# A change to a kernel

A Trainium2 kernel in Tile. Each change is traced through the code before it is run; then its result is given, and at the end why.

## The inputs

From the reference program:

~~~python
D_MODEL = 1024
BATCH = 1
SEQ = 1024
DEPTH = 1
N_ATTN_HEADS = 8
HEAD_DIM = 64
ATTN_WIDTH = N_ATTN_HEADS * HEAD_DIM
CONV_GROUPS = 8
CONV_WIDTH = 512
CONV_K = 3
D_FF = 4 * D_MODEL
PLE_DIM = 256
Q_BLOCK = 128
EPS = 1e-6
SPLIT_SIZES = (ATTN_WIDTH, ATTN_WIDTH, ATTN_WIDTH, CONV_WIDTH, CONV_WIDTH, CONV_WIDTH, D_MODEL, D_MODEL)
SPLIT_POINTS = tuple(int(v) for v in np.cumsum(SPLIT_SIZES)[:-1])
D_IN = sum(SPLIT_SIZES)
DEPTH_2 = 2
N_MEM = 256
BLOCK_Q = 128
MIX_WIDTH = D_MODEL
MEM_WIDTH = D_MODEL // 4
MAIN_WIDTH = MIX_WIDTH - MEM_WIDTH
MEM_HEADS = 4
MEM_DIM = MEM_WIDTH // MEM_HEADS
MLA_V = 64
MLA_HEADS = MAIN_WIDTH // MLA_V
MLA_NOPE = 64
MLA_ROPE = 32
MLA_QK = MLA_NOPE + MLA_ROPE
Q_LORA = 384
KV_LORA = 256
ROPE_THETA = 10000.0
MAX_POS_OFFSET = 4096
FOX_DIM = 64
FOX_HEADS = MAIN_WIDTH // FOX_DIM
N_A = (DEPTH_2 + 1) // 2
N_B = DEPTH_2 // 2
A_IN = Q_LORA + KV_LORA + MLA_ROPE + MEM_WIDTH + MIX_WIDTH
_drawn_inputs = setup_inputs
def setup_inputs(seed=0):
    out = dict(first_inputs(seed))
    for name, value in second_inputs(seed + 1).items():
        if name != "x":
            out[name + "_2"] = value
    return out
def setup_inputs(seed=0):
    import zlib
    import numpy as np
    out = dict(_drawn_inputs(seed))
    spreads = {}
    factors = {'g_ple': 8.0,
     'norm_pre_2': 5.145,
     'norm_post_2': 7.744,
     'mem_norm_2': 8.0,
     'q_norm_a_2': 8.0,
     'kv_norm_a_2': 8.0}
    for name, (base, spread) in spreads.items():
        noise = np.random.default_rng([zlib.crc32(name.encode()), seed]).standard_normal(out[name].shape)
        drawn = base * np.exp(spread * noise) if base else spread * noise
        out[name] = __import__('jax').numpy.asarray(drawn.astype(out[name].dtype))
    for name, factor in factors.items():
        out[name] = (out[name] * factor).astype(out[name].dtype)
    return out
~~~

## The kernel

This version passes the check below. Parts that the changes do not touch are left out, as marked.

~~~python
import math
from contextlib import ExitStack
import concourse.bass as bass
import concourse.tile as tile
from concourse import mybir
from concourse._compat import with_exitstack
F32 = mybir.dt.float32
F32R = mybir.dt.float32r
BF16 = mybir.dt.bfloat16
I32 = mybir.dt.int32
AF = mybir.ActivationFunctionType
ALU = mybir.AluOpType
AX = mybir.AxisListType
PSUM = bass.MemoryType.PSUM
DRAM = bass.MemoryType.DRAM
P = 128
S = 1024
D = 1024
H = 512
NT = S // P
EPS = 1e-6
NEG = -1e30
TWO_PI = 2.0 * math.pi
class Net:
    def __init__(self, ctx, tc, a):
        self.tc, self.nc, self.a = tc, tc.nc, a
        nc = self.nc
        self.const = ctx.enter_context(tc.tile_pool(name="const", bufs=1))
        self.w = ctx.enter_context(tc.tile_pool(name="w", bufs=2))
        self.wx, self.wn = None, 0
        self.sm = ctx.enter_context(tc.tile_pool(name="sm", bufs=6))
        self.dram = ctx.enter_context(tc.tile_pool(name="dram", bufs=1, space=DRAM))
        c = self.const
        self.ident = c.tile([P, P], F32, name="ident")
# ... lines 35 to 37 left out
        self.identb = c.tile([P, P], BF16, name="identb")
        nc.vector.tensor_copy(out=self.identb, in_=self.ident)
        self.mask_lt = c.tile([P, P], BF16, name="mask_lt")
        self.mask(self.mask_lt, ALU.is_gt)
        self.eps = c.tile([P, 1], F32, name="eps")
        nc.vector.memset(self.eps, EPS)
        self.use_sqrt = True
        self.act_hi = c.tile([P, 8, S], F32R, name="act_hi")
        self.act_lo = c.tile([P, 8, S], F32R, name="act_lo")
        self.xd = self.dram.tile([S, D], F32, name="xd")
    def mask(self, out, keep):
        nc = self.nc
        n = out.shape[-1]
        if n > P:
            nc.vector.memset(out[:, :n - P], 0.0)
        with self.tc.tile_pool(name="mk", bufs=1) as mk:
            m = mk.tile([P, P], F32, name="maskf")
            nc.vector.memset(m, 0.0)
            nc.gpsimd.affine_select(out=m, in_=m, pattern=[[-1, P]], compare_op=keep, fill=NEG, base=0,
                                    channel_multiplier=1)
            nc.vector.tensor_copy(out=out[:, n - P:], in_=m)
    def run(self, stages):
        for s in stages:
            with ExitStack() as st:
                if isinstance(s, tuple):
                    self.dense(st)
                for name in (s if isinstance(s, tuple) else (s,)):
                    getattr(self, name)()
    def dense(self, st):
        self.wx = st.enter_context(self.tc.tile_pool(name="wx", bufs=4))
        st.callback(lambda: setattr(self, "wx", None))
    def split_w(self, src, n, name="w"):
# ... lines 70 to 75 left out
        raw = self.w.tile([P, n], F32, name=f"{name}_raw", tag="wraw")
        nc.sync.dma_start(out=raw, in_=src)
        hi = pool.tile([P, n], F32R, name=f"{name}_hi", tag=f"{tag}_hi")
        lo = pool.tile([P, n], F32R, name=f"{name}_lo", tag=f"{tag}_lo")
# ... lines 80 to 82 left out
    def split(self, hi, lo, src, scale=None):
        nc = self.nc
        if scale is None:
            nc.scalar.activation(out=hi, in_=src, func=AF.Copy)
            nc.vector.tensor_tensor(out=lo, in0=src, in1=hi.bitcast(F32), op=ALU.subtract)
        else:
            nc.scalar.activation(out=hi, in_=src, func=AF.Copy, scale=scale)
            nc.vector.scalar_tensor_tensor(out=lo, in0=src, scalar=scale, in1=hi.bitcast(F32),
                                           op0=ALU.mult, op1=ALU.subtract)
    def mm3(self, out, pairs):
        nc = self.nc
        n = len(pairs)
        for i, ((sh, sl), (mh, ml)) in enumerate(pairs):
            nc.tensor.matmul(out, lhsT=sh, rhs=mh, start=(i == 0), stop=False)
            nc.tensor.matmul(out, lhsT=sh, rhs=ml, start=False, stop=False)
            nc.tensor.matmul(out, lhsT=sl, rhs=mh, start=False, stop=(i == n - 1))
    def proj_T(self, out, w, wcol, act, kts, half, a0=0):
        lo_, hi_ = half * H, half * H + H
        self.mm3(out, [((w[0][:, wcol(k)], w[1][:, wcol(k)]),
                        (act[0][:, a0 + k, lo_:hi_], act[1][:, a0 + k, lo_:hi_])) for k in range(kts)])
    def bcast(self, pool, src, n, name, tag=None):
        t = pool.tile([P, n], F32, name=name, tag=tag or name)
        self.nc.sync.dma_start(out=t, in_=src.broadcast_to([P, n]))
        return t
    def rstd(self, ss, n):
        v = self.nc.vector
        x, y, t, u = (self.sm.tile([P, 1], F32, name=f"rstd_{k}") for k in "xytu")
# ... lines 110 to 119 left out
        for _ in range(2):
# ... lines 121 to 125 left out
    def sumsq(self, src, junk, name="ss"):
        ss = self.sm.tile([P, 1], F32, name=name, bufs=None if name == "ss" else 1)
        self.nc.scalar.activation(out=junk, in_=src, func=AF.Square, accum_out=ss)
        return ss
    def norm(self, x, g, xn):
        r = self.rstd(self.sumsq(x, xn), x.shape[-1])
        self.nc.vector.scalar_tensor_tensor(out=xn, in0=x, scalar=r, in1=g, op0=ALU.mult, op1=ALU.mult)
    def transpose_split(self, xn, pst, t, hi, lo, nk, k0):
        nc = self.nc
        for b in range(0, nk, 4):
            m = min(4, nk - b)
            tp = pst.tile([P, H], F32, name="tp", tag="T")
            for j in range(m):
                nc.tensor.transpose(tp[:, j * P:(j + 1) * P], xn[:, (b + j) * P:(b + j + 1) * P], self.ident)
            v = tp[:, :m * P].rearrange("p (k t) -> p k t", k=m)
            self.split(hi[:, k0 + b:k0 + b + m, t * P:(t + 1) * P], lo[:, k0 + b:k0 + b + m, t * P:(t + 1) * P], v)
    def norm_T(self, x, g, pool, pst, t, hi, lo, bufs=None):
        xn = pool.tile([P, D], F32, name="xn", bufs=bufs)
        self.norm(x, g, xn)
        self.transpose_split(xn, pst, t, hi, lo, 8, 0)
    def attn_item(self, A, it):
        nc = self.nc
        c, off = it["chunk"], it["head"]
        for j in range(4):
            i = 4 * c + j
            nk = it["nk"] or (i + 1) * P
            npad = max(nk, 256)
            p = A["pp"].tile([P, max(256, (i + 1) * P)], F32, name=f"p{i}", tag=f"P{i}", bufs=A["p_bufs"][c])
            added = it["mask"](i, p[:, :nk]) if it["mask"] else None
            if npad <= H and A["sb"][0] and j % 2 == 0:
                s = A["ps_s"].tile([P, H], F32, name="s_ps", tag="S1", bufs=A["sb"][0])
            else:
                s = A["ps_s"].tile([P, S], F32, name="s_ps", tag="S2", bufs=A["sb"][1])
            qs = slice(i * P, (i + 1) * P)
            for k0 in range(0, npad, H):
                k1 = min(npad, k0 + H)
                k1 = max(k1, k0 + 256)
                sl = slice(k0, k1)
                diag = it["kind"] == "stick" and k0 <= i * P < k1
# ... lines 165 to 168 left out
                if diag:
                    nc.tensor.matmul(s[:, i * P:(i + 1) * P], lhsT=self.identb, rhs=self.mask_lt,
                                     start=False, stop=True)
            if it["kind"] == "stick":
                keep = A["tmp"].tile([P, S], F32, name="keep")
                rr = A["tmp"].tile([P, S + 1], F32, name="rr")
                nc.scalar.activation(out=keep[:, :nk], in_=s[:, :nk], func=AF.Sigmoid, scale=-1.0)
                nc.scalar.activation(out=p[:, :nk], in_=s[:, :nk], func=AF.Sigmoid)
                nc.gpsimd.memset(rr[:, nk:nk + 1], 1.0)
                rev = slice(nk - 1, None, -1)
                nc.vector.tensor_tensor_scan(out=rr[:, rev], data0=keep[:, rev], data1=keep[:, rev],
                                             initial=1.0, op0=ALU.mult, op1=ALU.bypass)
                nc.vector.tensor_tensor(out=p[:, :nk], in0=p[:, :nk], in1=rr[:, 1:nk + 1], op=ALU.mult)
            else:
                mx = self.sm.tile([P, 1], F32, name="mx")
                if it["mask"]:
                    nc.vector.tensor_tensor_reduce(out=p[:, :nk], in0=s[:, :nk], in1=added,
                                                   scale=-it["scale"], scalar=-NEG, op0=ALU.add, op1=ALU.min,
                                                   accum_out=mx)
                else:
                    nc.vector.tensor_scalar(out=p[:, :nk], in0=s[:, :nk], scalar1=-it["scale"], scalar2=None,
                                            op0=ALU.mult, op1=ALU.min, accum_out=mx)
                if j == 0:
                    it["sum"] = self.sm.tile([P, 4], F32, name="sums")
                nc.scalar.activation(out=p[:, :nk], in_=p[:, :nk], func=AF.Exp, scale=-1.0, bias=mx,
                                     accum_out=it["sum"][:, j:j + 1])
                if j == 3:
# ... lines 196 to 198 left out
    def row_sums(self, A, it):
        nc = self.nc
        c, b = it["chunk"], it["head"]
        rs = self.sm.tile([P, 4], F32, name="rs")
        nc.vector.reciprocal(out=rs, in_=it["sum"])
        if A["gain"] != 1.0:
            nc.vector.tensor_scalar(out=rs, in0=rs, scalar1=A["gain"], scalar2=None, op0=ALU.mult)
        row = self.dram.tile([1, H], F32, name="row_sums", bufs=4)
        nc.sync.dma_start(out=row.rearrange("o (j p) -> p (o j)", p=P), in_=rs)
        if b == 0:
            it["rows"][c] = A["pp"].tile([P, H], F32, name="rows", tag=f"rows{c}", bufs=1)
        nc.sync.dma_start(out=it["rows"][c][b * 64:(b + 1) * 64, :], in_=row.broadcast_to([64, H]))
    def attn_out(self, A, it):
        nc = self.nc
        c = it["chunk"]
        nkt = 2 if it["nk"] else 4 * c + 4
        o = A["ps_o"].tile([P, H], F32, name="o_ps", tag="O")
        def av(k, q0, ph, pl):
            nc.tensor.matmul(o[:, q0:], lhsT=it["v"](k), rhs=ph[:, q0:], start=(k == 0), stop=False)
            nc.tensor.matmul(o[:, q0:], lhsT=it["v"](k), rhs=pl[:, q0:], start=False, stop=(k == nkt - 1))
        late = []
        for k in range(nkt):
            j0 = 0 if it["nk"] else max(0, k - 4 * c)
            tp = A["ps_t"].tile([P, H], F32, name="tp_at", tag="T")
            for j in range(j0, 4):
                nc.tensor.transpose(tp[:, j * P:(j + 1) * P], it["p"][j][:, k * P:(k + 1) * P], self.ident)
            q0 = j0 * P
            ph = A["pp"].tile([P, H], F32R, name="ph", tag="ph", bufs=3)
            pl = A["pp"].tile([P, H], F32R, name="pl", tag="pl", bufs=3)
            self.split(ph[:, q0:], pl[:, q0:], tp[:, q0:])
            late.append((k, q0, ph, pl))
            if len(late) > 2:
                av(*late.pop(0))
            if k % 2 == 1:
                yield
        for x in late:
            av(*x)
        b = it["head"] % 2
        if b == 0:
            it["opair"][c] = A["pp"].tile([P, H], F32, name="opair", tag=f"opair{c}", bufs=1)
        op = it["opair"][c]
        mine, other = slice(b * 64, b * 64 + 64), slice(64 - b * 64, 128 - b * 64)
        nc.scalar.activation(out=op[mine, :], in_=o[other, :], func=AF.Copy)
        nc.vector.tensor_tensor(out=op[mine, :], in0=o[mine, :], in1=op[mine, :], op=ALU.add)
        if b == 1:
            if it["rows"]:
                nc.gpsimd.tensor_tensor(out=op, in0=op, in1=it["rows"][c], op=ALU.mult)
            it["done"](c, op)
        yield
    def qk_evac(self, ps, half, T, what, scale=None, n=H):
        nc = self.nc
        sl = slice(half * H, half * H + n)
        a, b = slice(0, 64), slice(64, 128)
        def hi(dst, src):
            nc.scalar.activation(out=dst, in_=src, func=AF.Copy, scale=1.0 if scale is None else scale)
        def lo(dst, src, h):
            if scale is None:
                nc.vector.tensor_tensor(out=dst, in0=src, in1=h.bitcast(F32), op=ALU.subtract)
            else:
                nc.vector.scalar_tensor_tensor(out=dst, in0=src, scalar=scale, in1=h.bitcast(F32),
                                               op0=ALU.mult, op1=ALU.subtract)
        if what == "q":
            hi(T["qa"][a, sl], ps[a, :])
            hi(T["qb"][b, sl], ps[b, :])
            lo(T["qa"][b, sl], ps[a, :], T["qa"][a, sl])
            lo(T["qb"][a, sl], ps[b, :], T["qb"][b, sl])
        else:
            hi(T["ka"][a, sl], ps[a, :])
            hi(T["kb"][b, sl], ps[b, :])
            lo(T["kl"][a, sl], ps[a, :], T["ka"][a, sl])
            lo(T["kl"][b, sl], ps[b, :], T["kb"][b, sl])
            nc.sync.dma_start(out=T["ka"][b, sl].bitcast(F32), in_=T["ka"][a, sl].bitcast(F32))
            nc.sync.dma_start(out=T["kb"][a, sl].bitcast(F32), in_=T["kb"][b, sl].bitcast(F32))
    def v_evac(self, A, ps, T, half, n=H):
        nc = self.nc
        vt = A["qk"].tile([P, H], F32, name="vt", tag="vt", bufs=1)
        nc.scalar.activation(out=vt[:, :n], in_=ps, func=AF.Copy)
        m = n // P
        tp = A["ps_t"].tile([P, H], F32, name="tp_v", tag="T")
        for j in range(m):
            nc.tensor.transpose(tp[:, j * P:(j + 1) * P], vt[:, j * P:(j + 1) * P], self.ident)
        src = tp[:, :n].rearrange("p (k h d) -> p k h d", k=m, h=2)
        dst = T["v"][:, half * 4:half * 4 + m]
        for h in range(2):
            self.split(dst[:, :, h, 0, :], dst[:, :, h, 1, :], src[:, :, h, :])
    def ps_proj(self, A):
        if A["early"]:
            A["turn"] = (A["turn"] + 1) % 3
            if A["turn"]:
                return A["ps_s"].tile([P, S], F32, name="ps_m2", tag="S2", bufs=A["sb"][1])[:, :H]
        return A["ps_m"].tile([P, H], F32, name="ps_m", tag=A["tag_m"])
    def pair_tiles(self, A, p, n=S):
        q = A["qk"]
        T = {k: q.tile([P, S], F32R, name=f"{k}_{p}", tag=k) for k in ("qa", "qb", "ka", "kb", "kl")}
        T["v"] = q.tile([P, 8, 2, 2, 64], F32R, name=f"v_{p}", tag="v")
        return T
    def pair_items(self, T, kind, mask, scale, done, extra=None, nk=None):
        items = []
        opair, rows = {}, {}
        for h in range(2):
            x = "qa" if h == 0 else "qb"
# ... lines 300 to 304 left out
            for c in range(2):
                items.append(dict(head=h, chunk=c, kind=kind, mask=masked, scale=scale, nk=nk, qk=ops,
                                  v=(lambda k, h=h: T["v"][:, k, h, :, :].rearrange("p a d -> p (a d)")),
                                  opair=opair, rows=rows, p={}, done=done))
        return items
    def attn_pools(self, st, banks, stick=False):
        tc = self.tc
        A = {"sb": banks[:2], "early": True, "turn": 0, "gain": 1.0, "p_bufs": (1, 1)}
        A["qk"] = st.enter_context(tc.tile_pool(name="qk", bufs=2))
        A["pp"] = st.enter_context(tc.tile_pool(name="pp", bufs=2))
        if stick:
            A["tmp"] = st.enter_context(tc.tile_pool(name="tmp", bufs=1))
        A["ps_s"] = st.enter_context(tc.tile_pool(name="ps_s", bufs=1, space=PSUM))
        A["ps_t"] = st.enter_context(tc.tile_pool(name="ps_t", bufs=banks[2], space=PSUM))
        A["ps_o"] = st.enter_context(tc.tile_pool(name="ps_o", bufs=banks[4], space=PSUM))
        A["ps_m"], A["tag_m"] = A["ps_t"], "T"
        if banks[3]:
            A["ps_m"], A["tag_m"] = st.enter_context(tc.tile_pool(name="ps_m", bufs=banks[3], space=PSUM)), "m"
        return A
    @staticmethod
    def merge(a, na, b, nb):
        ia = ib = 0
        da = db = False
        while not (da and db):
            if not da and (db or ia * nb <= ib * na):
                if next(a, StopIteration) is StopIteration:
                    da = True
                ia += 1
            elif not db:
                if next(b, StopIteration) is StopIteration:
                    db = True
                ib += 1
    def run_pairs(self, A, producers, items_of, extra=None):
        n = len(producers)
        for _ in producers[0][1]():
            pass
        A["early"] = False
        pend = None
        for p in range(n):
            dense = ([producers[p + 1]] if p + 1 < n else []) + (extra[p] if extra else [])
            items = items_of(p)
            if A["p_bufs"][1] > 1:
                items = [items[i] for i in ((0, 2, 1, 3), (1, 3, 0, 2))[p % 2]]
            def chain(gs):
                for _, g in gs:
                    yield from g()
            def attn(last):
                nonlocal pend
                for it in items:
                    g1 = self.attn_item(A, it)
                    g2 = self.attn_out(A, pend) if pend is not None else iter(())
                    per = 1 if pend is None or pend["chunk"] == 0 or pend["nk"] else 2
                    for _ in g1:
                        yield
# ... lines 359 to 364 left out
                if last:
                    for _ in self.attn_out(A, pend):
                        yield
            self.merge(attn(p == n - 1), 24 if items[0]["nk"] else 32, chain(dense), max(1, sum(d[0] for d in dense)))
    def start(self):
        nc, tc, a = self.nc, self.tc, self.a
        self.pp = self.dram.tile([S, D], F32, name="pp")
        with ExitStack() as st:
            one = st.enter_context(tc.tile_pool(name="st1", bufs=1))
            xp = st.enter_context(tc.tile_pool(name="xp", bufs=3))
            psm = st.enter_context(tc.tile_pool(name="pss", bufs=4, space=PSUM))
            pst = st.enter_context(tc.tile_pool(name="pst", bufs=2, space=PSUM))
            xs = []
            for t in range(NT):
                x = one.tile([P, D], F32, name=f"x0_{t}")
                xs.append(x)
            nc.sync.dma_start(out=xs[0], in_=a["x"][0:P, :])
            ph = one.tile([P, 2, S], F32R, name="pT_hi")
            pl = one.tile([P, 2, S], F32R, name="pT_lo")
            wp = []
            for k in range(2):
                raw = xp.tile([P, S], F32, name="p_raw", bufs=1)
# ... lines 387 to 390 left out
            for t in range(NT):
# ... lines 392 to 395 left out
                for n in range(2):
                    sl = slice(n * H, n * H + H)
                    ps = psm.tile([P, H], F32, name="ps_pp")
                    self.mm3(ps, [((ph[:, k, ts], pl[:, k, ts]), (wp[k][0][:, sl], wp[k][1][:, sl]))
                                  for k in range(2)])
                    o = xp.tile([P, H], F32, name="pp_o")
                    nc.scalar.activation(out=o, in_=ps, func=AF.Copy)
                    nc.sync.dma_start(out=self.pp[ts, sl], in_=o)
    def conv(self):
# ... lines 405 to 408 left out
        sT = self.sT = self.dram.tile([8, P, S], F32, name="sT")
        bg = self.bg = self.const.tile([P, 16], F32, name="bg")
        nc.sync.dma_start(out=bg, in_=a["b_gate"])
        wc = self.const.tile([P, 4, 3], F32, name="wc")
        nc.sync.dma_start(out=wc, in_=a["w_conv"])
        with ExitStack() as st:
            cv = st.enter_context(tc.tile_pool(name="cv", bufs=1))
            c2 = st.enter_context(tc.tile_pool(name="c2", bufs=2))
            psm = st.enter_context(tc.tile_pool(name="psm", bufs=6, space=PSUM))
            ch = cv.tile([P, 4, S], F32R, name="ch")
            cl = cv.tile([P, 4, S], F32R, name="cl")
            for m in range(4):
                u = c2.tile([P, S + 2], F32, name="u")
                nc.gpsimd.memset(u[:, 0:2], 0.0)
                cc = c2.tile([P, S], F32, name="cc")
                y = c2.tile([P, S], F32, name="yc")
                for gi in (16, 20, 12):
                    w = self.split_w(a["w_in"][gi + m], 1024)
                    for h in range(2):
                        ps = psm.tile([P, H], F32, name="ps")
# ... lines 429 to 443 left out
            for m in range(8):
                w = self.split_w(a["w_in"][32 + m], 1024)
                w2 = self.split_w(a["w_conv_out"][m], 512)
                s = c2.tile([P, S], F32, name="s_yc")
                for h in range(2):
                    sl = slice(h * H, h * H + H)
                    ps = psm.tile([P, H], F32, name="ps")
                    self.proj_T(ps, w, col, act, 8, h)
                    nc.scalar.activation(out=s[:, sl], in_=ps, func=AF.Sigmoid, bias=bg[:, 8 + m:9 + m])
                    ps2 = psm.tile([P, H], F32, name="ps")
# ... lines 454 to 456 left out
    def stick(self):
# ... lines 458 to 462 left out
        gaT = self.gaT = self.dram.tile([8, P, S], F32, name="gaT")
        oT = self.oT = self.dram.tile([4, 2, P, S], F32, name="oT")
        with ExitStack() as st:
            A = self.attn_pools(st, (0, 2, 2, 1, 1), stick=True)
            Ts = {}
            def produce(p):
                def gen():
                    T = Ts[p] = self.pair_tiles(A, p)
                    for gi, what in ((4, "k"), (8, "v"), (0, "q")):
                        w = self.split_w(a["w_in"][gi + p], 1024)
                        for h in range(2):
                            ps = self.ps_proj(A)
                            self.proj_T(ps, w, col, act, 8, h)
                            if what == "v":
                                self.v_evac(A, ps, T, h)
                            else:
                                self.qk_evac(ps, h, T, what, 0.125 if what == "q" else None)
                            yield
                return gen
            def gate(m):
                def gen():
                    w = self.split_w(a["w_in"][24 + m], 1024)
                    for h in range(2):
                        ps = self.ps_proj(A)
                        self.proj_T(ps, w, col, act, 8, h)
                        s = A["pp"].tile([P, H], F32, name="ga", tag="ga", bufs=1)
                        nc.scalar.activation(out=s, in_=ps, func=AF.Sigmoid, bias=bg[:, m:m + 1])
                        nc.sync.dma_start(out=gaT[m, :, h * H:h * H + H], in_=s)
                        yield
                return gen
            def items_of(p):
                def done(c, op):
                    oh = A["pp"].tile([P, H], F32R, name="oh", tag="oh", bufs=1)
                    ol = op.bitcast(F32R)
                    self.split(oh, ol, op)
                    nc.sync.dma_start(out=oT[p, 0, :, c * H:c * H + H], in_=oh.bitcast(F32))
                    nc.sync.dma_start(out=oT[p, 1, :, c * H:c * H + H], in_=ol.bitcast(F32))
                return self.pair_items(Ts[p], "stick", None, 1.0, done)
            self.run_pairs(A, [(6, produce(p)) for p in range(4)], items_of,
                           [[], [], [(2, gate(0))], [(2, gate(m)) for m in range(1, 6)]])
# ... lines 503 to 505 left out
    def mix(self):
# ... lines 507 to 511 left out
        with ExitStack() as st:
            cv = st.enter_context(tc.tile_pool(name="mxo", bufs=1))
            c2 = st.enter_context(tc.tile_pool(name="mx2", bufs=2))
            psm = st.enter_context(tc.tile_pool(name="psmx", bufs=6, space=PSUM))
            oh = cv.tile([P, 4, S], F32R, name="oh4")
            ol = cv.tile([P, 4, S], F32R, name="ol4")
            w0 = self.split_w(a["w_attn_out"][0], 512)
            for h in range(2):
                sl = slice(h * H, h * H + H)
                for p in range(4):
                    nc.sync.dma_start(out=oh[:, p, sl].bitcast(F32), in_=oT[p, 0, :, sl])
                    nc.sync.dma_start(out=ol[:, p, sl].bitcast(F32), in_=oT[p, 1, :, sl])
            for m in range(8):
                w = self.split_w(a["w_attn_out"][m], 512) if m else w0
                ga = c2.tile([P, S], F32, name="ga_m")
                s = c2.tile([P, S], F32, name="s_m")
                nc.sync.dma_start(out=ga, in_=gaT[m])
                nc.sync.dma_start(out=s, in_=sT[m])
                for h in range(2):
                    sl = slice(h * H, h * H + H)
                    ps = psm.tile([P, H], F32, name="ps_y")
# ... lines 533 to 536 left out
    def out_stage(self, wsrc, gpost, gpre, xsrc, xdst, filler=None):
        nc, tc = self.nc, self.tc
        hi, lo = self.act_hi, self.act_lo
        with ExitStack() as st:
            xp = st.enter_context(tc.tile_pool(name="xpo", bufs=2))
            one = st.enter_context(tc.tile_pool(name="one", bufs=1))
            psm = st.enter_context(tc.tile_pool(name="pso", bufs=6, space=PSUM))
            pst = st.enter_context(tc.tile_pool(name="psto", bufs=2, space=PSUM))
            gp = self.bcast(one, gpost, D, "gpost")
            gn = self.bcast(one, gpre, D, "gpre") if gpre is not None else None
            r0 = one.tile([P, NT, H], F32, name="r0")
            late, s0 = [], {}
            def turn(xn, t):
                self.transpose_split(xn, pst, t, hi, lo, 8, 0)
            for n in range(2):
                ws = [self.split_w(wsrc[n, k], 1024) for k in range(4)]
                half = slice(n * H, n * H + H)
                def mm(r, k, ts):
                    wh, wl = (w[:, (k % 2) * H:(k % 2) * H + H] for w in ws[k // 2])
                    a, b = hi[:, k, ts], lo[:, k, ts]
                    nc.tensor.matmul(r, lhsT=a, rhs=wh, start=(k == 0), stop=False)
                    nc.tensor.matmul(r, lhsT=a, rhs=wl, start=False, stop=False)
                    nc.tensor.matmul(r, lhsT=b, rhs=wh, start=False, stop=(k == 7))
                first = 4 if n == 0 else 1
                rs = {}
                for t0, t1 in [(0, first)] + [(t, t + 1) for t in range(first, NT)]:
                    for t in range(t0, t1):
                        rs[t] = psm.tile([P, H], F32, name="r_o", tag="r")
# ... lines 565 to 567 left out
                    for t in range(t0, t1):
                        ts = slice(t * P, (t + 1) * P)
                        r = rs[t]
                        junk = xp.tile([P, H], BF16, name="junk_o", bufs=1)
# ... lines 572 to 575 left out
                        x = xp.tile([P, D], F32, name="x_o")
                        nc.sync.dma_start(out=x, in_=xsrc[ts, :])
                        r1 = xp.tile([P, H], F32, name="r1")
# ... lines 579 to 587 left out
                        if gn is not None:
                            xn = xp.tile([P, D], F32, name="xn", bufs=4)
# ... lines 590 to 597 left out
    def mlp(self):
# ... lines 599 to 602 left out
        with ExitStack() as st:
            fp = st.enter_context(tc.tile_pool(name="fp", bufs=3))
            f2 = st.enter_context(tc.tile_pool(name="f2", bufs=2))
            fs = {}
            def up_half(j, w, h, psm):
                if h == 0:
                    fs[j] = (fp.tile([P, S], F32R, name="fh"), fp.tile([P, S], F32R, name="fl"))
                ps = psm.tile([P, H], F32, name="ps_f", tag="r")
                self.proj_T(ps, w, col, act, 8, h)
                sl = slice(h * H, h * H + H)
                rl = f2.tile([P, H], F32, name="rl")
                nc.scalar.activation(out=rl, in_=ps, func=AF.Relu)
                nc.vector.tensor_tensor(out=rl, in0=rl, in1=rl, op=ALU.mult)
                self.split(fs[j][0][:, sl], fs[j][1][:, sl], rl)
            def up_w(js):
                return [(j, self.split_w(a["w_up"][j], 1024)) for j in js]
            w01 = []
            def filler(psm):
                w01.extend(up_w([0, 1]))
                for j, w in w01:
                    up_half(j, w, 0, psm)
            self.out_stage(a["w_o"], a["g_post_mix"], a["g_pre_mlp"], a["x"], self.xd, filler)
            self.use_sqrt = False
            ac = st.enter_context(tc.tile_pool(name="acc", bufs=1))
            gl = st.enter_context(tc.tile_pool(name="gl", bufs=2))
            f3 = st.enter_context(tc.tile_pool(name="f3", bufs=2))
            psm = st.enter_context(tc.tile_pool(name="psf", bufs=6, space=PSUM))
            pst = st.enter_context(tc.tile_pool(name="pstf", bufs=2, space=PSUM))
            acc = ac.tile([P, NT, D], F32, name="acc")
            def gain(src):
                g = gl.tile([P, D], F32, name="gain", tag="gain")
                nc.sync.dma_start(out=g, in_=src.broadcast_to([P, D]))
                return g
            def up(js):
                ws = up_w(js)
                for h in range(2):
                    for j, w in ws:
                        up_half(j, w, h, psm)
            gp, gn = gain(a["g_post_mlp"]), gain(a["g_ple"])
            def final(t):
                ts = slice(t * P, (t + 1) * P)
                x = f3.tile([P, D], F32, name="x_f", bufs=1)
                nc.sync.dma_start(out=x, in_=self.xd[ts, :])
                xt = acc[:, t, :]
                xn[t] = f3.tile([P, D], F32, name="xn")
                q = self.rstd(self.sumsq(xt, xn[t]), D)
                nc.vector.scalar_tensor_tensor(out=xt, in0=xt, scalar=q, in1=gp, op0=ALU.mult, op1=ALU.mult)
                nc.gpsimd.tensor_tensor(out=xt, in0=xt, in1=x, op=ALU.add)
                self.norm(xt, gn, xn[t])
            xn = {}
            def turn(t):
                self.transpose_split(xn[t], pst, t, hi, lo, 8, 0)
            def down(js, after=None):
                ws = [self.split_w(a["w_down"][j], 1024) for j in js]
                for t in range(NT):
                    ts = slice(t * P, (t + 1) * P)
                    for n in range(2):
                        sl = slice(n * H, n * H + H)
                        ps = psm.tile([P, H], F32, name="ps_d", tag="r")
# ... lines 662 to 669 left out
            def ple(n, t, ws):
                ts = slice(t * P, (t + 1) * P)
                sl = slice(n * H, n * H + H)
                ps = psm.tile([P, H], F32, name="ps_pg", tag="r")
                self.mm3(ps, [((hi[:, k, ts], lo[:, k, ts]),
                               tuple(w[:, (k % 2) * H:(k % 2) * H + H] for w in ws[k // 2])) for k in range(8)])
                g = f2.tile([P, H], F32, name="g_p", tag="rl")
                pp = f3.tile([P, H], F32, name="pp_t", bufs=1)
                nc.sync.dma_start(out=pp, in_=self.pp[ts, sl])
                nc.scalar.activation(out=g, in_=ps, func=AF.Sigmoid)
                nc.vector.tensor_tensor(out=g, in0=g, in1=pp, op=ALU.mult)
                nc.gpsimd.tensor_tensor(out=acc[:, t, sl], in0=acc[:, t, sl], in1=g, op=ALU.add)
# ... lines 682 to 690 left out
            def after(t):
                final(t)
                if t == 0:
                    wg.extend(self.split_w(a["w_ple_gate"][0, k], 1024) for k in range(4))
                if t > 1:
                    ple(0, t - 2, wg)
                if t > 0:
                    turn(t - 1)
# ... lines 699 to 705 left out
            for t in range(NT):
                ple(1, t, w1)
                nc.sync.dma_start(out=self.xd[t * P:(t + 1) * P, :], in_=acc[:, t, :])
                xn[t] = f3.tile([P, D], F32, name="xn")
# ... lines 710 to 713 left out
            self.gT = self.dram.tile([8, P, S], F32, name="gT_a")
            self.g01 = [self.split_w(a["w_a_gate"][m], 1024) for m in range(2)]
            for m in range(2):
                ps = psm.tile([P, H], F32, name="ps_g", tag="r")
                self.proj_T(ps, self.g01[m], col, act, 8, 0)
                g = f2.tile([P, H], F32, name="g_p", tag="rl")
# ... lines 720 to 722 left out
    def mem_norm(self, one, pst):
        nc, a = self.nc, self.a
        g = self.bcast(one, a["mem_norm_2"], D, "g_mem", "qm_qa")
        self.mT = (one.tile([P, 8, 256], F32R, name="mh"), one.tile([P, 8, 256], F32R, name="ml"))
        for t in range(2):
            x = one.tile([P, D], F32, name="m0", tag="qm_qb")
            nc.sync.dma_start(out=x, in_=a["mem_2"][t * P:(t + 1) * P, :])
            xn = one.tile([P, D], F32, name="xn_m", tag="rope_lo")
            self.norm(x, g, xn)
            self.transpose_split(xn, pst, t, *self.mT, 8, 0)
    def mem(self, psm, pst, two):
        nc, a = self.nc, self.a
        self.mkv = self.dram.tile([2, 2, 5, P, 256], F32, name="mkv")
        A = {"qk": two, "ps_t": pst}
        mh, ml = self.mT
        for l in range(2):
            for p in range(2):
                T = {k: two.tile([P, 256], F32R, name=f"m_{k}", tag=k) for k in ("ka", "kb", "kl")}
                T["v"] = two.tile([P, 2, 2, 2, 64], F32R, name="m_v", tag="v")
                for what, gi in (("k", p), ("v", 2 + p)):
                    w = self.split_w(a["w_mem_kv_2"][l, gi], 1024)
                    ps = psm.tile([P, 256], F32, name="ps_mem", tag="ad")
# ... lines 745 to 754 left out
    def load_mkv(self, l, p, T):
        nc = self.nc
        for j, k in enumerate(("ka", "kb", "kl")):
            nc.sync.dma_start(out=T[k][:, 0:256].bitcast(F32), in_=self.mkv[l, p, j])
        nc.sync.dma_start(out=T["v"][:, 0:2].bitcast(F32).rearrange("p k h a d -> p k (h a d)"),
                          in_=self.mkv[l, p, 3:5].rearrange("k p n -> p k n"))
    def gated(self, A, yT, kt, gate):
        nc = self.nc
        def done(c, op):
            sl = slice(c * H, c * H + H)
            nc.gpsimd.tensor_tensor(out=op, in0=op, in1=gate(c), op=ALU.mult)
            yh = A["pp"].tile([P, H], F32R, name="yh", tag="oh", bufs=1)
            yl = op.bitcast(F32R)
            nc.scalar.activation(out=yh, in_=op, func=AF.Copy)
            nc.gpsimd.tensor_tensor(out=yl, in0=op, in1=yh.bitcast(F32), op=ALU.subtract)
            nc.sync.dma_start(out=yT[kt, 0, :, sl], in_=yh.bitcast(F32))
            nc.sync.dma_start(out=yT[kt, 1, :, sl], in_=yl.bitcast(F32))
        return done
    def load_y(self, yT):
        nc = self.nc
        for h in range(2):
            sl = slice(h * H, h * H + H)
            for k in range(8):
                nc.sync.dma_start(out=self.act_hi[:, k, sl].bitcast(F32), in_=yT[k, 0, :, sl])
                nc.sync.dma_start(out=self.act_lo[:, k, sl].bitcast(F32), in_=yT[k, 1, :, sl])
    def rope_table(self, pool, cs, cos):
        nc = self.nc
        turn = 0.25 if cos else 0.0
        rc = pool.tile([P, 2], F32, name="rope_c")
        nc.sync.dma_start(out=rc, in_=self.a["rope_const"])
        pi = pool.tile([P, S], I32, name="pos_i", tag="qm_qa")
        nc.sync.dma_start(out=pi, in_=self.a["positions_2"].broadcast_to([P, S]))
        k = pool.tile([P, S], F32, name="rope_k", tag="qm_qb")
        nc.vector.tensor_copy(out=k, in_=pi)
        nc.vector.tensor_scalar(out=cs, in0=k, scalar1=rc[:, 0:1], scalar2=None, op0=ALU.mult)
        big = 1.5 * 2.0 ** 23
        nc.vector.tensor_scalar(out=k, in0=cs, scalar1=1.0 / TWO_PI, scalar2=turn, op0=ALU.mult, op1=ALU.add)
        nc.vector.tensor_scalar(out=k, in0=k, scalar1=big, scalar2=None, op0=ALU.add)
        nc.vector.tensor_scalar(out=k, in0=k, scalar1=-big, scalar2=None, op0=ALU.add)
# ... lines 794 to 798 left out
        lim = 3.1415925
        nc.vector.tensor_scalar(out=cs, in0=cs, scalar1=turn * TWO_PI, scalar2=lim, op0=ALU.add, op1=ALU.min)
        nc.vector.tensor_scalar(out=cs, in0=cs, scalar1=-lim, scalar2=None, op0=ALU.max)
        nc.scalar.activation(out=cs, in_=cs, func=AF.Sin)
        if not cos:
            nc.vector.tensor_scalar(out=cs, in0=cs, scalar1=rc[:, 1:2], scalar2=None, op0=ALU.mult)
    def layer_a(self):
# ... lines 806 to 810 left out
        qmd = self.qmd = self.dram.tile([2, 2, P, S], F32, name="qmd")
        self.krd = self.dram.tile([96, S], F32, name="krd")
        qrd = self.qrd = self.dram.tile([12, 96, S], F32, name="qrd")
        self.vd_a = self.dram.tile([6, P, NT, 256], F32, name="vd_a")
        with ExitStack() as s2:
            d1 = s2.enter_context(tc.tile_pool(name="ad1", bufs=1))
            d2 = s2.enter_context(tc.tile_pool(name="ad2", bufs=2))
            psm = s2.enter_context(tc.tile_pool(name="psad", bufs=6, space=PSUM))
            pst = s2.enter_context(tc.tile_pool(name="pstad", bufs=2, space=PSUM))
            gq = self.bcast(d1, a["q_norm_a_2"], 384, "g_q")
            gkv = self.bcast(d1, a["kv_norm_a_2"], 256, "g_kv")
            def unit(w, h):
                ps = psm.tile([P, H], F32, name="ps_ad", tag="ad")
                self.proj_T(ps, w, col, act, 8, h)
                return ps
            def gate(m, w, h):
                ps = unit(w, h)
                g = d2.tile([P, H], F32, name="g_ad", tag="kr1")
                nc.scalar.activation(out=g, in_=ps, func=AF.Silu)
                nc.sync.dma_start(out=gT[m, :, h * H:h * H + H], in_=g)
# ... lines 831 to 836 left out
            cos = d1.tile([P, S], F32, name="cos")
            sin = d1.tile([P, S], F32, name="sin")
            self.rope_table(d1, cos, True)
            self.rope_table(d1, sin, False)
            krt = d1.tile([P, S], F32R, name="krt", tag="rope_hi")
            w = self.split_w(a["w_a_kr"], 1024)
            for h in range(2):
                sl = slice(h * H, h * H + H)
                ps = unit(w, h)
                t1 = d2.tile([32, H], F32, name="kr1")
                t2 = d2.tile([32, H], F32, name="kr2")
# ... lines 848 to 853 left out
            for p in range(2):
                T = {k: d1.tile([P, S], F32R, name=f"qm_{k}", tag=f"qm_{k}") for k in ("qa", "qb")}
# ... lines 856 to 862 left out
            xq = d1.tile([P, NT, 384], F32, name="xq")
            late = []
            def c_part(t, n, ws, kp):
                ts = slice(t * P, (t + 1) * P)
                ps = psm.tile([P, n], F32, name="ps_c", tag="ad")
                self.mm3(ps, [((hi[:, k, ts], lo[:, k, ts]),
                               tuple(w[:, (k % kp) * n:(k % kp) * n + n] for w in ws[k // kp])) for k in range(8)])
                return ps
            for t in range(NT):
                self.norm(c_part(t, 384, wq, 2), gq, xq[:, t, :])
            for t in range(NT):
                ps = c_part(t, 256, wkv, 4)
                xkv = d2.tile([P, 256], F32, name="xkv", bufs=3)
# ... lines 876 to 881 left out
            for g in range(3):
                w = self.split_w(a["w_mla_r"][g], 768)
                rh = d1.tile([P, S], F32R, name="rope_hi", tag="rope_hi")
                rl = d1.tile([P, S], F32R, name="rope_lo", tag="rope_lo")
                for h in range(2):
                    sl = slice(h * H, h * H + H)
                    ts = []
                    for x, table in enumerate((cos, sin)):
                        ps = psm.tile([P, H], F32, name="ps_r", tag="ad")
                        self.proj_T(ps, w, lambda k: slice(k * 256 + x * P, k * 256 + x * P + P), act, 3, h)
                        ts.append(d2.tile([P, H], F32, name="rope_t", tag=f"kr{x + 1}"))
                        nc.vector.tensor_tensor(out=ts[x], in0=ps, in1=table[:, sl], op=ALU.mult)
                    nc.gpsimd.tensor_tensor(out=ts[0], in0=ts[0], in1=ts[1], op=ALU.add)
                    self.split(rh[:, sl], rl[:, sl], ts[0])
                for j, x in enumerate((rh, rl, rh)):
# ... lines 897 to 904 left out
    def values(self, vd, ws, n, kp, kts, psm, tag, pool, tags):
        hi, lo = self.act_hi, self.act_lo
        for t in range(NT):
            ts = slice(t * P, (t + 1) * P)
            ps = psm.tile([P, n], F32, name="ps_v", tag=tag)
            self.mm3(ps, [((hi[:, k, ts], lo[:, k, ts]), tuple(w[:, (j % kp) * n:(j % kp) * n + n] for w in ws[j // kp]))
                          for j, k in enumerate(kts)])
            v = pool.tile([P, n // 64, 2, 64], F32R, name="v_t", tag=tags[t % len(tags)])
            self.split(v[:, :, 0, :], v[:, :, 1, :], ps.rearrange("p (h d) -> p h d", d=64))
            self.nc.sync.dma_start(out=vd[:, :, t, :].rearrange("q p c -> p q c"),
                                   in_=v.bitcast(F32).rearrange("p (q h) a d -> p q (h a d)", h=2))
    def load_v(self, vd, T):
        self.nc.sync.dma_start(out=T["v"].bitcast(F32).rearrange("p k h a d -> p k (h a d)"), in_=vd)
    def attn_a(self):
# ... lines 919 to 922 left out
        yT = self.yTd = self.dram.tile([8, 2, P, S], F32, name="yT_a")
        gT, qmd = self.gT, self.qmd
        with ExitStack() as st:
            one = st.enter_context(tc.tile_pool(name="a1", bufs=1))
            krt = hi[0:96, 7, :]
            below = one.tile([P, S], BF16, name="below")
            self.mask(below, ALU.is_ge)
            nc.sync.dma_start(out=krt.bitcast(F32), in_=self.krd)
            A = self.attn_pools(st, (0, 2, 3, 0, 1))
            A["p_bufs"] = (1, 2)
# ... lines 933 to 935 left out
            def produce(i):
                kind, p = kinds[i]
                def gen_mem():
                    T = Ts[i] = self.pair_tiles(A, i)
                    self.load_mkv(0, p, T)
                    nc.sync.dma_start(out=T["qa"].bitcast(F32), in_=qmd[p, 0])
                    nc.sync.dma_start(out=T["qb"].bitcast(F32), in_=qmd[p, 1])
                    yield
                def gen():
                    T = Ts[i] = self.pair_tiles(A, i)
# ... lines 946 to 957 left out
            def items_of(i):
                kind, p = kinds[i]
                kt = 6 + p if kind == "mem" else p
                gt = [A["pp"].tile([P, H], F32, name="gt", tag=f"gt{c}", bufs=1) for c in range(2)]
                for c in range(2):
                    nc.sync.dma_start(out=gt[c], in_=gT[kt, :, c * H:c * H + H])
                done = self.gated(A, yT, kt, lambda c: gt[c])
                if kind == "mem":
                    return self.pair_items(Ts[i], "soft", None, 1.0, done, nk=256)
                return self.pair_items(Ts[i], "soft", lambda h: lambda i, p: below[:, S - p.shape[-1]:],
                                       96.0 ** -0.5, done, extra=[(q, krt) for q in Ts[i]["qr"]])
            self.run_pairs(A, [produce(i) for i in range(8)], items_of)
        with ExitStack() as st:
# ... lines 971 to 973 left out
    def fox_gates(self, st):
# ... lines 975 to 977 left out
        d1 = st.enter_context(tc.tile_pool(name="bd1", bufs=1))
        bf = d1.tile([12, 1], F32, name="bf")
        nc.sync.dma_start(out=bf, in_=a["b_f_2"])
        one_c = d1.tile([12, 1], F32, name="one_c")
        nc.vector.memset(one_c, 1.0)
        mn = d1.tile([12, S], F32, name="mn")
        e = d1.tile([12, S], F32, name="e_f")
        wf = []
        def part(psm, h):
            if not wf:
                wf.append(self.split_w(a["w_b_f"], 1024))
            sl = slice(h * H, h * H + H)
            ps = psm.tile([P, H], F32, name="ps_f", tag="r")
            self.proj_T(ps, wf[0], col, act, 8, h)
            nc.vector.tensor_scalar(out=mn[:, sl], in0=ps[0:12, :], scalar1=bf, scalar2=0.0, op0=ALU.add, op1=ALU.min)
            nc.scalar.activation(out=e[:, sl], in_=ps[0:12, :], func=AF.Abs, bias=bf)
        self.out_stage(a["w_out_2"][0], a["norm_post_2"][0:1], a["norm_pre_2"][1:2], self.xd, self.xd,
                       lambda psm: part(psm, 0))
        with tc.tile_pool(name="psbd", bufs=1, space=PSUM) as psm:
# ... lines 997 to 1000 left out
        F = e
        nc.vector.tensor_tensor_scan(out=F, data0=mn, data1=mn, initial=0.0, op0=ALU.add, op1=ALU.bypass)
        self.f_rows = self.dram.tile([12, S], F32, name="f_rows")
        nc.sync.dma_start(out=self.f_rows, in_=F)
        self.f_col = self.const.tile([P, NT, 12], F32, name="f_col")
        with tc.tile_pool(name="psft", bufs=1, space=PSUM) as psm:
            ps = psm.tile([P, NT, 12], F32, name="ps_ft")
# ... lines 1008 to 1010 left out
    def layer_b(self):
# ... lines 1012 to 1014 left out
        yT = self.yTd = self.dram.tile([8, 2, P, S], F32, name="yT_b")
        with ExitStack() as st:
            A = self.attn_pools(st, (1, 1, 3, 1, 1))
# ... lines 1018 to 1020 left out
            def produce(i):
                kind, p = kinds[i]
                def gen():
                    T = Ts[i] = self.pair_tiles(A, i)
# ... lines 1025 to 1027 left out
                    else:
                        for h in range(2):
                            T["f", h] = A["qk"].tile([P, S], F32, name="f_row", tag=f"f_row{h}", bufs=1)
# ... lines 1031 to 1044 left out
            def gate(i):
                kind, p = kinds[i]
                def gen():
                    w = self.split_w(a["w_b_gate"][6 + p if kind == "mem" else p], 1024)
                    for h in range(2):
                        ps = self.ps_proj(A)
                        self.proj_T(ps, w, col, act, 8, h)
                        g = gts[i, h] = A["pp"].tile([P, H], F32, name="gt", tag=f"gt{h}", bufs=1)
                        nc.scalar.activation(out=g, in_=ps, func=AF.Tanh, scale=0.5)
                        nc.vector.scalar_tensor_tensor(out=g, in0=g, scalar=1.0, in1=ps, op0=ALU.add, op1=ALU.mult)
                        yield
                return (2, gen)
            def items_of(i):
                kind, p = kinds[i]
                T = Ts[i]
                done = self.gated(A, yT, 6 + p if kind == "mem" else p, lambda c: gts[i, c])
                if kind == "mem":
                    return self.pair_items(T, "soft", None, 1.0, done, nk=256)
                return self.pair_items(T, "soft", lambda h: fox(A, T, p, h), 1.0, done)
            def fox(A, T, p, h):
                def other(i, g):
                    nk = g.shape[-1]
                    nc.gpsimd.tensor_scalar(out=g, in0=T["f", h][:, :nk], scalar1=-1.0,
                                            scalar2=self.f_col[:, i, 2 * p + h:2 * p + h + 1], op0=ALU.mult, op1=ALU.add)
                    d = g[:, nk - P:]
                    nc.gpsimd.affine_select(out=d, in_=d, pattern=[[-1, P]], compare_op=ALU.is_ge, fill=NEG,
                                            base=0, channel_multiplier=1)
                    return g
                return other
# ... lines 1074 to 1078 left out
STAGES = (("start", "conv"), "stick", ("mix", "mlp", "layer_a"), "attn_a", "layer_b")
@with_exitstack
def tile_net(ctx: ExitStack, tc: tile.TileContext, args: dict):
    Net(ctx, tc, args).run(STAGES)
def lay_out(inputs):
    import numpy as np
    def cols(w):
        k, f = w.shape
        return np.ascontiguousarray(w.reshape(k // P, P, f // P, P).transpose(2, 1, 0, 3).reshape(f // P, P, k))
    def halves(w):
        return np.ascontiguousarray(w.reshape(4, 2, P, 2, H).transpose(3, 0, 2, 1, 4).reshape(2, 4, P, 1024))
    def rows(w):
        k, f = w.shape
        return np.ascontiguousarray(w.reshape(k // P, P, f))
# ... lines 1093 to 1135 left out
    row = np.arange(P)
# ... lines 1137 to 1139 left out
def kernel(**inputs):
# ... lines 1141 to 1145 left out
    for name, v in lay_out(inputs).items():
        v = np.ascontiguousarray(v)
        arrays[f"in_{name}"] = v
        args[name] = nc.dram_tensor(f"in_{name}", v.shape, mybir.dt.from_np(v.dtype), kind="ExternalInput").ap()
    args["out"] = nc.dram_tensor("out_x", (S, D), F32, kind="ExternalOutput").ap()
# ... lines 1151 to 1155 left out
~~~

## The check

Each version is built for the chip and then run in the instruction-level simulator with its race detector on. The run must end, and the outputs must be finite and agree with the reference within bounds. A version can fail by a data race, a semaphore race, a deadlock, NaN or inf, wrong values, a read of memory that it has not written, or a refusal by the build. The simulator fills memory that was never written with NaN and refuses most reads of bytes that still belong to an earlier tile. Tile gives a tile its slot at its first write; tiles of one tag take their slots in the order in which the code first writes them, while other ready work may be reordered; a deadlock over slots is found when the kernel is built.

## Change 1, to the kernel above

~~~diff
--- before.py
+++ after.py
@@ -150,7 +150,8 @@
             i = 4 * c + j
             nk = it["nk"] or (i + 1) * P
             npad = max(nk, 256)
-            p = A["pp"].tile([P, max(256, (i + 1) * P)], F32, name=f"p{i}", tag=f"P{i}", bufs=A["p_bufs"][c])
+            room = i if nk <= (i + 1) * P else 4
+            p = A["pp"].tile([P, (room + 1) * P], F32, name=f"p{i}", tag=f"P{room}", bufs=1)
             added = it["mask"](i, p[:, :nk]) if it["mask"] else None
             if npad <= H and A["sb"][0] and j % 2 == 0:
                 s = A["ps_s"].tile([P, H], F32, name="s_ps", tag="S1", bufs=A["sb"][0])
@@ -206,8 +207,8 @@
         row = self.dram.tile([1, H], F32, name="row_sums", bufs=4)
         nc.sync.dma_start(out=row.rearrange("o (j p) -> p (o j)", p=P), in_=rs)
         if b == 0:
-            it["rows"][c] = A["pp"].tile([P, H], F32, name="rows", tag=f"rows{c}", bufs=1)
-        nc.sync.dma_start(out=it["rows"][c][b * 64:(b + 1) * 64, :], in_=row.broadcast_to([64, H]))
+            it["rows"][c] = A["pp"].tile([P, H], F32R, name="rows", tag=f"rows{c}", bufs=1)
+        nc.sync.dma_start(out=it["rows"][c][b * 64:(b + 1) * 64, :].bitcast(F32), in_=row.broadcast_to([64, H]))
     def attn_out(self, A, it):
         nc = self.nc
         c = it["chunk"]
@@ -242,8 +243,8 @@
         nc.vector.tensor_tensor(out=op[mine, :], in0=o[mine, :], in1=op[mine, :], op=ALU.add)
         if b == 1:
             if it["rows"]:
-                nc.gpsimd.tensor_tensor(out=op, in0=op, in1=it["rows"][c], op=ALU.mult)
-            it["done"](c, op)
+                nc.gpsimd.tensor_tensor(out=op, in0=op, in1=it["rows"][c].bitcast(F32), op=ALU.mult)
+            it["done"](c, op, it["rows"].get(c))
         yield
     def qk_evac(self, ps, half, T, what, scale=None, n=H):
         nc = self.nc
@@ -309,7 +310,7 @@
         return items
     def attn_pools(self, st, banks, stick=False):
         tc = self.tc
-        A = {"sb": banks[:2], "early": True, "turn": 0, "gain": 1.0, "p_bufs": (1, 1)}
+        A = {"sb": banks[:2], "early": True, "turn": 0, "gain": 1.0}
         A["qk"] = st.enter_context(tc.tile_pool(name="qk", bufs=2))
         A["pp"] = st.enter_context(tc.tile_pool(name="pp", bufs=2))
         if stick:
@@ -343,8 +344,6 @@
         for p in range(n):
             dense = ([producers[p + 1]] if p + 1 < n else []) + (extra[p] if extra else [])
             items = items_of(p)
-            if A["p_bufs"][1] > 1:
-                items = [items[i] for i in ((0, 2, 1, 3), (1, 3, 0, 2))[p % 2]]
             def chain(gs):
                 for _, g in gs:
                     yield from g()
@@ -491,7 +490,7 @@
                         yield
                 return gen
             def items_of(p):
-                def done(c, op):
+                def done(c, op, _):
                     oh = A["pp"].tile([P, H], F32R, name="oh", tag="oh", bufs=1)
                     ol = op.bitcast(F32R)
                     self.split(oh, ol, op)
@@ -760,10 +759,10 @@
                           in_=self.mkv[l, p, 3:5].rearrange("k p n -> p k n"))
     def gated(self, A, yT, kt, gate):
         nc = self.nc
-        def done(c, op):
+        def done(c, op, rows):
             sl = slice(c * H, c * H + H)
             nc.gpsimd.tensor_tensor(out=op, in0=op, in1=gate(c), op=ALU.mult)
-            yh = A["pp"].tile([P, H], F32R, name="yh", tag="oh", bufs=1)
+            yh = rows
             yl = op.bitcast(F32R)
             nc.scalar.activation(out=yh, in_=op, func=AF.Copy)
             nc.gpsimd.tensor_tensor(out=yl, in0=op, in1=yh.bitcast(F32), op=ALU.subtract)
@@ -929,7 +928,6 @@
             self.mask(below, ALU.is_ge)
             nc.sync.dma_start(out=krt.bitcast(F32), in_=self.krd)
             A = self.attn_pools(st, (0, 2, 3, 0, 1))
-            A["p_bufs"] = (1, 2)
             kinds = [("mla", p) for p in range(6)] + [("mem", 0), ("mem", 1)]
             Ts = {}
             slots = [(hi[0:96, 5, :], hi[0:96, 6, :]), (lo[0:96, 5, :], lo[0:96, 6, :])]
~~~

### Trace

1. The diff, hunk by hunk.
 - `attn_item`: the score tile goes from width `max(256, (i + 1) * P)`, tag `P{i}`, `bufs=A["p_bufs"][c]` to width `(room + 1) * P`, tag `P{room}`, `bufs=1`.
 - `row_sums`: `rows` becomes F32R, and the DMA writes it through `.bitcast(F32)`.
 - `attn_out`: the multiply reads `rows` bitcast to F32, and `done` takes a third argument.
 - `attn_pools`, `run_pairs`, `attn_a`: the key `p_bufs` and the reordering of items are removed.
 - `stick`: `done(c, op, _)`.
 - `gated`: `yh` is now the `rows` tile instead of a tile of tag `oh`.

2. Widths of the score tile. On causal items nk = (i+1)*128, so room = i and the width equals nk: i=0 gives 128 columns, i=3 gives 512, i=7 gives 1024. On mem items nk = 256: at i=0, 256 <= 128 is false, so room = 4 and the width is 640; i=1 gives 256, i=4 gives 640, i=7 gives 1024. Tag P4 therefore holds only 640-column tiles.
 Does anything reach past column 128 of the narrowed i=0 tile? The printed writes all use `p[:, :nk]`. `npad` = 256 governs the score PSUM tile, not `p`. The transposes read `it["p"][j][:, k * P:(k + 1) * P]` with `j0 = max(0, k - 4 * c)`; for c=0, j=0 is read only at k=0, columns 0..127. For c=1, j=0 (i=4) is read at k=0..4, up to column 640 exactly. For mem, nkt=2 reads columns 0..255 and every mem tile has at least 256. The fox mask takes `g[:, nk - P:]`, which is 0..127 at nk=128. Indices stay inside.
 Lines 165 to 168 and 196 to 198 are left out.

3. Slots with one buffer, causal items. With the reorder gone, the items run h0c0, h0c1, h1c0, h1c1. Tags P0..P3 serve chunk 0 and P4..P7 chunk 1. Item h1c0 writes P0 while `attn_out` of h0c1 is the pending one; the readers of h0c0's P0 were emitted with h0c1. The next pair's h0c0 writes P0 after the old h1c0's readers, emitted with h1c1. A single buffer is enough, because chunks alternate across pairs too.

4. Slots on mem items: tag P4 is used at i=0 (chunk 0) and at i=4 (chunk 1), so consecutive items collide there. Mem h0c0 holds P4, P1, P2, P3; mem h0c1 wants P4, P5, P6, P7. In code, the first write of h0c1's P4 can precede the transposes that read h0c0's P4. Can this be a deadlock?
 The new write is the DVE `tensor_scalar` into `p`, which must wait for the old tile's transposes. Those need the old item's four tiles (already written by code of the earlier item), `ident` and a slot of tag T. A T slot is freed by `self.split(ph[:, q0:], pl[:, q0:], tp[:, q0:])`, which needs `ph`/`pl` slots, freed by `av`, which needs `o` and `T["v"]` of the old pair. None of these reads the new `p`. Hence the edge runs one way: new P4 after old transposes.

5. Does tag order close a loop? `mx` is written by the same blocked instruction, so j=1's `mx` waits behind it and the new item stalls at j=0, holding up to two S2 slots in `attn_a`, or S1 and S2 in `layer_b`. `attn_out` uses T, O, `ph`, `pl`, `opair` and, in `done`, no `mx` and no S slot. Scores of the new item that lack an S slot are simply not ready, and ready transposes may be scheduled ahead of them. So the old readers proceed and P4 is released.

6. The transition mla to mem in `attn_a`: `kinds` puts the mem pairs at 6 and 7. The first mem item's P4 meets pending mla h1c1, whose p[0] is read at k=0..4. To reach k=4, `late` holds k=0..2 in three `ph` slots; `if len(late) > 2:` pops k=0 before k=3 is written. The `av` matmuls depend on `o` (previous one evacuated by the previous item's tail) and on pair 5's `v`. Nothing there waits on pair 6.
 Other T users then? `ps_proj` draws tag T in `attn_a` since banks[3] is 0, but producer 7 is `gen_mem`, printed as DMAs only. In `layer_b`, projections use tag m. Parts of its `gen` and `kinds` are left out; the printed dependencies give no edge from a T tile to the new item's `p`. Mem to mem (pair 6 h1c1 to pair 7 h0c0) repeats the same one-way edge with nkt=2. At the end `if last:` drains the final pending item.

7. Item order and the other single-buffer tags. `opair{c}` is made by head 0 and finished by head 1 of the same chunk: opair0 spans h0c0 to h1c0, opair1 spans h0c1 to h1c1, separate tags. `gt1` of the next pair is first written by a DMA issued in `items_of`, while `done(1, ...)` of the old pair comes later in code. That old `done` reads the old `gt[1]` and needs only old data, so the DMA waits and no cycle forms. `gt0`'s old reader was emitted with h1c1, before it.

8. `rows` as `yh`. Who wrote it and who still needs it? Two DMAs fill partitions 0..63 and 64..127 (heads 0 and 1). The only reader is the GpSimd multiply at b == 1, followed by `op * gate`, then ACT `activation(out=yh, in_=op)`. Could ACT overwrite `rows` before the multiply has read it? Tile tracks the write-after-read on the same tile, and ACT's input `op` also comes from a GpSimd instruction that follows that multiply's result. Then `yl` subtracts `yh` from `op`, giving the same high and low parts as with a fresh tile; both go out by DMA.

9. Lifetime of `rows{c}` now extends to the DMA of `yh`. For c=0 it ends in `done(0)`, emitted with h1c1; the next write to rows0 is in the next pair's h0c0 `row_sums`. For c=1 `done(1)` is emitted with the next pair's h0c0, and the next rows1 tile belongs to h0c1. The call site of `row_sums` is left out, but by c and b it belongs to its own item. Each next write waits for a DMA already in code. Both heads' halves are needed by the multiply, which sits in head 1's `attn_out`; the tracked dependency orders it.

10. Legality. `rows` is [P, 512] F32R in SBUF; the DMA sees F32 on both sides, so no cast (a cast would need the GpSimd queue, per the Trainium skill's DMA page). GpSimd operands `op`, `rows` and `gate(c)` all lie in SBUF. ACT writes F32R SBUF as it did for tag `oh`. The tile feeds no matmul: it is bitcast and stored.

11. Names. `stick` has its `rows` dict empty, so `it["rows"].get(c)` returns None into `_`, and its own `oh` tile stays. `gated`'s `done` is reached only from soft items, whose `row_sums` fills `rows[c]`. The printed reads of `p_bufs` are all removed. Space shrinks: P4..P7 lose a buffer in `attn_a`, P0 halves, and tag `oh` goes from the gated pools; no sum is needed.

12. Weighing. No printed line yields a wrong index, an unwritten read, a race or a refusal. The riskiest new access is the mem item's first write to tag P4 while the previous item's P4 is unread; it closes on `av` and `self.split(ph...)` needing nothing from the new item. Second is ACT's write over `rows`, closed by the dependency through `op`. The remaining doubt lies in left-out lines of `layer_b` and `run_pairs`. The forecast is a pass.

Verdict before the run: it passes the check (chance of passing: 86 in 100).

### Result

The version passed the check.

## Why change 1 passed

A near version was refused by the build:

~~~text
ValueError: Not enough space for pool "pp" with 63 kb per partition, max_allocated=0 in MemoryType.SB. There was 58.5625 kb per partition left
  Pool allocated at kernel.py:314
  line 1152, in kernel: tile_net(tc, args)
~~~

From that version to this one (the hunks that bear on the fault; 4 others are left out):

~~~diff
--- before.py
+++ after.py
@@ -151,5 +151,6 @@
             nk = it["nk"] or (i + 1) * P
             npad = max(nk, 256)
-            p = A["pp"].tile([P, max(256, (i + 1) * P)], F32, name=f"p{i}", tag=f"P{i}", bufs=A["p_bufs"][c])
+            room = i if nk <= (i + 1) * P else 4
+            p = A["pp"].tile([P, (room + 1) * P], F32, name=f"p{i}", tag=f"P{room}", bufs=1)
             added = it["mask"](i, p[:, :nk]) if it["mask"] else None
             if npad <= H and A["sb"][0] and j % 2 == 0:
@@ -344,6 +345,4 @@
             dense = ([producers[p + 1]] if p + 1 < n else []) + (extra[p] if extra else [])
             items = items_of(p)
-            if A["p_bufs"][1] > 1:
-                items = [items[i] for i in ((0, 2, 1, 3), (1, 3, 0, 2))[p % 2]]
             def chain(gs):
                 for _, g in gs:
@@ -761,8 +760,8 @@
     def gated(self, A, yT, kt, gate):
         nc = self.nc
-        def done(c, op):
+        def done(c, op, rows):
             sl = slice(c * H, c * H + H)
             nc.gpsimd.tensor_tensor(out=op, in0=op, in1=gate(c), op=ALU.mult)
-            yh = A["pp"].tile([P, H], F32R, name="yh", tag="oh", bufs=1)
+            yh = rows
             yl = op.bitcast(F32R)
             nc.scalar.activation(out=yh, in_=op, func=AF.Copy)
@@ -930,5 +929,4 @@
             nc.sync.dma_start(out=krt.bitcast(F32), in_=self.krd)
             A = self.attn_pools(st, (0, 2, 3, 0, 1))
-            A["p_bufs"] = (2, 2)
             kinds = [("mla", p) for p in range(6)] + [("mem", 0), ("mem", 1)]
             Ts = {}
~~~

The near version allocated every score tag twice in `attn_a`. The unseen lines add nothing needed for the sum: P0 to P7 at `max(256, (i + 1) * P)` take 18.5 KiB, doubled 37. `rows0`/`rows1` (4), `ph` and `pl` (12), `opair` (4), `gt` (4) and `oh` (2) bring pool "pp" to 63 KiB, the message's figure, against 58.5625.

The rule is the message's: a pool larger than the remaining space is refused. Here `bufs=1`, `(room + 1) * P` and `yh = rows` bring the same sum to 18 + 24 = 42 KiB. The setting it replaced, `(1, 2)`, gives 57.5.

One buffer per tag could have cost the overlap between items. Without the reordering, causal items alternate chunks, so P0 to P3 and P4 to P7 are reused only two items later. Mem items have nk = 256, so i = 0 needs 256 columns; `room = i if nk <= (i + 1) * P else 4` moves that tile to P4, 640 columns wide. There consecutive items meet, and the new write waits for transposes of the old tile, which need nothing from the new item. The build found no cycle.

The trace in hindsight. The forecast was right. Steps 2 to 6 decided it: widths, then the one-way wait at tag P4. Recounted: 640 columns for P4, p[0] read at k = 0 to 4, three `ph` slots with k = 0 popped before k = 3. Step 11 made no space sum; it gives 42 KiB against 58.5625. Steps 3, 6 and 9 lean on left-out lines of `run_pairs`, `produce`, the `layer_b` generator and `attn_item` for the order of pending items and the `row_sums` call. The pass settles the doubts about a slot cycle at P4, at the build, and about the reuse of `rows` as `yh`, in the simulator; nothing was run on a chip.

To carry over. When buffers per tag are cut or a tag is shared by shape, list which consecutive items use that tag and check that the old tile's readers need nothing from the new item. Add up the pool in bytes against the space left.
